# A change to a kernel

A Trainium2 kernel in raw Bass. Each change is traced through the code before it is run; then its result is given, and at the end why.

## The inputs

From the reference program:

~~~python
D_MODEL = 1024
BATCH = 1
SEQ = 1024
DEPTH = 1
DEC_BATCH = 8
DEC_SEQ = 1
PAST_LEN = 2048
PAGE_SIZE = 128
HEAD_DIM = 64
N_HEADS = D_MODEL // HEAD_DIM
N_KV_HEADS = 4
GROUP = N_HEADS // N_KV_HEADS
D_ATTN = N_HEADS * HEAD_DIM
D_KV = N_KV_HEADS * HEAD_DIM
D_RNN = D_MODEL
RNN_BLOCKS = 16
RNN_BLOCK = D_RNN // RNN_BLOCKS
RNN_CONV = 4
RG_C = 8.0
D_FF = ((8 * D_MODEL // 3 + 127) // 128) * 128
FFN_CONV = 3
META_TOKENS = 16
BLOCK = 128
EPS = 1e-6
SB_SCALE = 1.0 / math.sqrt(HEAD_DIM)
SB_BIAS_INIT = -8.0
D_IN = D_ATTN + 2 * D_KV + 2 * D_RNN + 2 * D_MODEL
SPLITS = (D_ATTN, D_ATTN + D_KV, D_ATTN + 2 * D_KV, D_ATTN + 2 * D_KV + D_RNN,
          D_ATTN + 2 * D_KV + 2 * D_RNN)
kernel_name = 'hybrid_stickbreak_rglru_convffn_step'
~~~

The reference program's inputs, by name, type and shape:

~~~text
x_prompt: float32 [1, 1024, 1024]
x_sample: float32 [8, 1, 1024]
cache_k: float32 [1, 160, 128, 4, 64]
cache_v: float32 [1, 160, 128, 4, 64]
page_table: int32 [8, 16]
state_rnn_h: float32 [1, 8, 1024]
state_rnn_conv: float32 [1, 8, 3, 1024]
state_ffn_conv: float32 [1, 8, 2, 5632]
meta_tokens: float32 [16, 1024]
g_mix: float32 [1, 1024]
w_in: float32 [1, 1024, 5632]
sb_bias: float32 [1, 16]
w_rnn_conv: float32 [1, 4, 1024]
b_rnn_conv: float32 [1, 1024]
w_rgate: float32 [1, 16, 64, 64]
b_rgate: float32 [1, 1024]
w_igate: float32 [1, 16, 64, 64]
b_igate: float32 [1, 1024]
rglru_lambda: float32 [1, 1024]
w_out: float32 [1, 1024, 1024]
g_ffn: float32 [1, 1024]
w_up: float32 [1, 1024, 5632]
w_ffn_conv: float32 [1, 3, 5632]
b_ffn_conv: float32 [1, 5632]
w_down: float32 [1, 2816, 1024]
g_final: float32 [1024]
~~~

## The kernel

This version passes the check below. Parts that the changes do not touch are left out, as marked.

~~~python
import concourse.bass as bass
from concourse import mybir
from contextlib import ExitStack
F32, F32R, BF16, I32 = mybir.dt.float32, mybir.dt.float32r, mybir.dt.bfloat16, mybir.dt.int32
ALU, ACT = mybir.AluOpType, mybir.ActivationFunctionType
P = 128
D = 1024
KT = D // P
SEQ, META, DEC = 1024, 16, 8
HD, HEADS, KVH = 64, 16, 4
PROMPT = META + SEQ
FIRST = DEC
LAST = DEC + PROMPT
# ... lines 14 to 23 left out
R_CONVSTATE, R_H0, R_CONVW, R_CONVB, R_BR, R_BI, R_LAM, R_GMIX, R_GFFN, N_ROWS = 0, 24, 32, 36, 37, 38, 39, 40, 41, 42
F_STATE, F_W, F_B, F_ROWS = 0, 16, 19, 20
# ... lines 26 to 29 left out
def nth(turn, per_turn, index, credit=0):
    return turn * per_turn + (index + 1 + credit)
class Chain:
    def __init__(self, eng, sem):
        self.eng, self.sem, self.base, self.n = eng, sem, 0, 0
    def turn(self, base, i, per_turn):
        self.base, self.n = base + i * per_turn, 0
    def mark(self, ins):
        ins.then_inc(self.sem, 1)
        self.n += 1
    def step(self, ins):
        self.mark(ins)
        self.eng.wait_ge(self.sem, self.base + self.n)
# ... lines 43 to 52 left out
def phase_qkv(nc, g, sem):
    ctx = ExitStack()
    with ctx:
        sb = lambda name, shape, dt=F32: ctx.enter_context(nc.sbuf_tensor(name, shape, dt))
# ... lines 57 to 91 left out
        proj_out = sem("a_proj_out")
# ... lines 93 to 99 left out
        act_step = sem("a_act_step")
# ... lines 101 to 104 left out
        with nc.Block() as block:
            @block.sync
            def _(sp):
# ... lines 108 to 143 left out
                for t in range(TILES):
                    sp.wait_ge(kv_out, t + 1)
                    done = kv_stored[t % 4]
# ... lines 147 to 157 left out
                    else:
                        sp.dma_start(g.v_scr[r:r + P, :], kv_tok[:, t % 4, 256:512]).then_inc(done, 16)
                def q_pair(i, last):
                    for s in range(2):
# ... lines 162 to 167 left out
                        for h in range(2):
                            sp.dma_start(g.q_scr[bass.ds(i * 4 + 2 * s + h, 1), :, :].rearrange("a p c -> p (a c)"),
                                         q_stage[HD * h:HD * (h + 1), s, FIRST:LAST]).then_inc(q_stored[s], 16)
# ... lines 171 to 181 left out
            def _(pool):
# ... lines 183 to 195 left out
                pool.memset(g.n_hi[:, :, LAST:COLS].bitcast(F32), 0.0).then_inc(consts, 1)
                pool.memset(g.n_lo[:, :, LAST:COLS].bitcast(F32), 0.0).then_inc(consts, 1)
                def low_part(slot, index):
                    pool.wait_ge(w_hi_ready, index)
                    pool.tensor_tensor(w_lo[:, slot, :, :], w_raw[:, slot, :, :],
                                       w_hi[:, slot, :, :].bitcast(F32), ALU.subtract).then_inc(w_lo_ready, 1)
# ... lines 202 to 205 left out
            def _(act):
                own = Chain(act, act_step)
                act.sem_inc(proj_out, 2)
# ... lines 209 to 219 left out
                def evacuate(bank, index, out, scale):
                    act.wait_ge(proj_done, index + 6)
                    act.activation(out, proj[:, bank, 0:CW], ACT.Copy, scale=scale).then_inc(proj_out, 1)
# ... lines 223 to 227 left out
                for t in range(TILES + 1):
                    if t < TILES:
                        _, nr = token_tile(t)
                        act.wait_ge(meaned, t + 1)
                        act.activation(stat[0:nr, 2, t:t + 1], stat[0:nr, 1, t:t + 1], ACT.Sqrt).then_inc(rooted, 1)
# ... lines 233 to 243 left out
                act.activation(lam[:, 0, :], g.par[:, :, R_LAM], ACT.Abs).then_inc(act_step, 1)
                kv_piece(1)
                act.wait_ge(act_step, 1)
                act.activation(lam[:, 1, :], lam[:, 0, :], ACT.Exp, scale=-1.0).then_inc(lam_exp, 1)
# ... lines 248 to 265 left out
            def _(dve):
                own = Chain(dve, dve_step)
                def mean(t):
                    _, nr = token_tile(t)
                    dve.wait_ge(squared, t + 1)
                    dve.tensor_scalar(stat[0:nr, 1, t:t + 1], stat[0:nr, 0, t:t + 1], 1.0 / D, EPS,
                                      ALU.mult, ALU.add).then_inc(meaned, 1)
                mean(0)
                for t in range(TILES + 2):
                    if t + 1 < TILES:
                        mean(t + 1)
                    if t < TILES:
# ... lines 278 to 280 left out
                        dve.tensor_scalar(x_tok[0:nr, t, :], x_tok[0:nr, t, :], stat[0:nr, 2, t:t + 1], None,
                                          ALU.mult).then_inc(normed, 1)
# ... lines 283 to 287 left out
                    if 1 <= t <= TILES:
# ... lines 289 to 293 left out
                        dve.tensor_tensor(tmp[:, u % 2, :, 0:nr], xt[:, u % 2, :, 0:nr],
                                          g.par[:, :, R_GMIX:R_GMIX + 1].to_broadcast([P, KT, nr]),
                                          ALU.mult).then_inc(scaled, 1)
                    if t >= 2:
# ... lines 298 to 300 left out
                        dve.tensor_tensor(g.n_lo[:, :, c0:c0 + nr], tmp[:, u % 2, :, 0:nr],
                                          g.n_hi[:, :, c0:c0 + nr].bitcast(F32), ALU.subtract).then_inc(lo_ready, 1)
                    if t in (5, 7):
                        n = (t - 5) // 2
                        dve.wait_ge(w_hi_ready, n + 1)
                        dve.tensor_tensor(w_lo[:, n, :, :], w_raw[:, n, :, :], w_hi[:, n, :, :].bitcast(F32),
                                          ALU.subtract).then_inc(w_lo_ready, 1)
# ... lines 308 to 332 left out
                def q_pair(i):
                    for s in range(2):
                        dve.wait_ge(proj_out, nth(i, 6, 12 + 3 * s + 2, 2))
# ... lines 336 to 351 left out
            def _(pe):
                pe.sem_inc(proj_done, 6)
                pe.wait_ge(consts, 3)
                def first_piece(p, k0, k1):
                    j, c = FIRST_PIECES[p]
                    if k0 == 0:
# ... lines 358 to 361 left out
                        pe.wait_ge(proj_out, p + 1)
# ... lines 363 to 387 left out
                def tile(slot, index, first_chunk, base):
                    pe.wait_ge(w_lo_ready, index + 2)
                    for c in range(CHUNKS):
                        n = first_chunk + c
                        pe.wait_ge(proj_out, base + n + 1)
# ... lines 393 to 397 left out
                pe.wait_ge(proj_out, 2 + 12)
# ... lines 399 to 409 left out
QB = 64
# ... lines 411 to 431 left out
def key_blocks(b):
    if b % 2:
        first = META + QB
        return [(m, first + P * (m - 1), P) for m in range(1, (b - 1) // 2 + 1)] + [(0, 0, first)]
# ... lines 436 to 464 left out
CHUNK_ORDER = [(w, c) for w in ("xr", "ga") for c in range(CHUNKS)] + \
    [("gr", 0), ("gr", 1), ("rg", 0), ("rg", 1), ("gr", 2), ("gb", 0), ("rg", 2), ("ig", 0), ("gb", 1), ("ig", 1),
     ("gb", 2), ("ig", 2)]
CHUNK_BANK = (0, 1, 0, 1, 0, 1, 0, 1, 0, 0, 1, 0, 1, 1, 0, 0, 1, 0)
CHUNK_BEFORE = (-1, -2, 0, 1, 2, 3, 4, 5, 6, 8, 7, 9, 10, 12, 11, 14, 13, 15)
CHUNK_NS = len(CHUNK_ORDER)
GATE_FIRST = CHUNK_ORDER.index(("rg", 0))
TILE_LAST = tuple(CHUNK_ORDER.index((w, CHUNKS - 1)) for w in ("xr", "ga", "gr"))
GATE_AT = {10: 8, 11: 9, 13: 12, 14: 13, 15: 15, 16: 17}
EARLY_OUT = {15: (14,)}
def spread():
    pieces = [(n, k) for n, (what, _) in enumerate(CHUNK_ORDER) if what not in ("rg", "ig") for k in range(KT)]
    places, at = [], 0
    for s in range(SLOTS):
        count = 6 if s < 8 or s % 3 == 0 else 5
        here, at = pieces[at:at + count], at + count
        place = []
        for n, k in here:
# ... lines 483 to 485 left out
                place.append((n, k, k + 1))
        places.append(place)
    assert at == len(pieces)
    return places
PLACES = spread()
# ... lines 491 to 502 stand in the diff
        self.g = g
# ... lines 504 to 511 stand in the diff
                self.g.mix[:, bass.ds(i + 1, 1), :].rearrange("p a c -> p (a c)"))
    def act_step(self, act, i, out, in_, func, after=None, **kw):
        if after is not None:
            act.wait_ge(self.tail_act, nth(i, TAIL, after))
# ... lines 516 to 546 stand in the diff
        here, ga = self.views(i)
# ... lines 548 to 576 stand in the diff
    ctx = ExitStack()
    with ctx:
        sb = lambda name, shape, dt=F32: ctx.enter_context(nc.sbuf_tensor(name, shape, dt))
        pb = lambda name, shape: ctx.enter_context(nc.psum_tensor(name, shape, F32))
        w_raw = g.w_raw
        w_hi = sb("b_w_hi", [P, 2, KT, P], F32R)
# ... lines 583 to 590 left out
        bias = sb("b_bias", [P, 1])
        ident_b = sb("b_ident_b", [P, P], BF16)
        w_t = sb("b_w_t", [P, 4, 4, P])
        xr, xc, gr, gb, rg, ig, pc, rc = (branch.xr, branch.xc, branch.gr, branch.gb, branch.rg, branch.ig,
                                          branch.pc, branch.rc)
# ... lines 596 to 626 left out
        proj_out = sem("b_proj_out")
# ... lines 628 to 637 left out
        av_out = sem("b_av_out")
# ... lines 639 to 650 left out
        xc_ready = sem("b_xc_ready")
        act_step = sem("b_act_step")
        dve_step = sem("b_dve_step")
# ... lines 654 to 656 left out
        with nc.Block() as block:
            @block.sync
            def _(sp):
                def load_w(slot, index, col):
                    sp.wait_ge(w_lo_ready, index)
                    sp.dma_start(w_raw[:, slot, :, :], w_view[:, :, bass.ds(col, P)]).then_inc(w_in[slot], 16)
# ... lines 663 to 704 left out
                def turn_loads(i, group, fresh, following):
# ... lines 706 to 712 left out
                    sp.wait_ge(proj_done, nth(i, CHUNK_NS, CHUNK_NS - 1))
# ... lines 714 to 759 left out
            def _(pool):
# ... lines 761 to 765 left out
                for n, (part, value) in enumerate(((gate_w[:, :, :], 0.0), (xc[:, LAST:COLS], 0.0), (zd_wide[:, :, :], 0.0), (spd[:, :, PAGES:PAGES + 1], 0.0))):
                    pool.wait_ge(inits, n + 2)
                    pool.memset(part, value).then_inc(inits, 1)
            @block.scalar
            def _(act):
                own = Chain(act, act_step)
                act.sem_inc(proj_out, 2)
# ... lines 773 to 782 left out
                high_part(0, CHUNK_NS, 16)
                act.preload_act_table_set("natural_log_exp_and_others")
                def score_out(i, s, first):
# ... lines 786 to 788 left out
                    if not first or s >= 2:
                        act.wait_ge(arg_ready, nth(i, SLOTS, s - 2, 1))
                    if not first or s > LAG:
                        act.wait_ge(wt_turned, nth(i, GROUPS, group_of(s - LAG, 0) - 1, GROUPS))
                    if b == 16:
                        act.activation(so[:, 1024:nk], p_z_last, ACT.Abs, bias=bias[:, 0:1])
                        act.activation(zs[:, 1024:nk], p_z_last, ACT.Identity, bias=bias[:, 0:1])
# ... lines 796 to 799 left out
                    own.mark(act.activation(so, pz, ACT.Abs, bias=bias[:, 0:1]))
                    act.activation(zs, pz, ACT.Identity, bias=bias[:, 0:1]).then_inc(z_copied, 1)
                def chunk_out(i, n, first):
                    what, c = CHUNK_ORDER[n]
                    cols = slice(CW * c, CW * (c + 1))
                    if what == "ga":
                        out = g.mix[:, bass.ds(i + 1, 1), cols].rearrange("p a c -> p (a c)")
# ... lines 807 to 815 stand in the diff
                    act.wait_ge(arg_ready, nth(i, SLOTS, s, 1))
                    act.activation(z[:, z_cols(s)], z[:, z_cols(s)], ACT.Exp).then_inc(w_ready, 1)
                def slots(i, first):
# ... lines 819 to 840 stand in the diff
                            own.step(act.activation(softd[:, :, :], softd[:, :, :], ACT.Exp, scale=-1.0))
                            act.activation(softd[:, :, :], softd[:, :, :], ACT.Ln, bias=1.0).then_inc(softd_done, 1)
                        for n in EARLY_OUT.get(s, ()):
                            chunk_out(i, n, first)
                        so = sums[:, soft_cols(s)]
                        act.wait_ge(act_step, own.base + own.n)
                        own.step(act.activation(so, so, ACT.Exp, scale=-1.0))
                        act.activation(so, so, ACT.Ln, bias=1.0).then_inc(soft_done, 1)
# ... lines 849 to 856 stand in the diff
                    assert own.n == 2 * SLOTS + 3
                slots(0, True)
                with act.Fori(1, KT, 1) as i:
                    slots(i, False)
                weights(KT, -2)
                weights(KT, -1)
                act.wait_ge(proj_out, nth(KT, CHUNK_NS, -1, 2))
                branch.act_gates(act, KT - 1)
            @block.vector
            def _(dve):
                own = Chain(dve, dve_step)
                for s, n in ((summed, 2), (arg_ready, 1), (wt_out, 2), (av_out, 1), (att_out, 1), (vd_copied, 1)):
# ... lines 869 to 874 stand in the diff
                def low_part(slot, index):
                    dve.wait_ge(w_hi_ready, index)
                    dve.tensor_tensor(w_lo[:, slot, :, :], w_raw[:, slot, :, :],
                                      w_hi[:, slot, :, :].bitcast(F32), ALU.subtract).then_inc(w_lo_ready, 1)
                low_part(0, 1)
                def turn_out(i, s, n):
                    b, q0, nq, nk = unit(s)
                    q = group_of(s, n)
                    here, rows = len(key_groups(b)[n]), min(nk, P)
                    dve.wait_ge(wt_turned, nth(i, GROUPS, q, GROUPS))
                    dve.wait_ge(av_group, nth(i, GROUPS, w_t_before(q), GROUPS))
                    dve.tensor_copy(w_t[0:rows, W_T_AT[q % GROUPS], 0:here, :],
                                    p_wt[0:rows, p_wt_at(q), 0:here, :]).then_inc(wt_out, 1)
                def values_out(i, s):
# ... lines 889 to 891 left out
                    dve.tensor_copy(g.mix[:, bass.ds(i if s >= 0 else i - 1, 1), FIRST + q0:FIRST + q0 + nq]
# ... lines 893 to 897 left out
                def summing(i, u):
# ... lines 899 to 901 left out
                    dve.tensor_tensor_scan(pos[:, ::-1], so[:, ::-1], pos[:, ::-1], 0.0, ALU.add, ALU.add)\
                       .then_inc(summed, 1)
                def argument(i, u):
                    dve.wait_ge(summed, nth(i, SLOTS, u, 2))
                    dve.tensor_tensor(z[:, z_cols(u)], z[:, z_cols(u)], sums[:, pos_cols(u)],
                                      ALU.subtract).then_inc(arg_ready, 1)
# ... lines 908 to 931 stand in the diff
                            own.step(ins)
                        else:
                            ins.then_inc(xc_ready, 1)
                CONV_STEPS = 8 + 2 + 2
                def decode(i, s):
                    if s == 11:
                        dve.wait_ge(softd_done, nth(i, 1, 0))
                        dve.tensor_tensor(spd[:, :, 0:PAGES], softd[:, :, :], posd[:, :, :],
                                          ALU.add).then_inc(posd_done, 1)
# ... lines 941 to 943 left out
                        dve.tensor_tensor_scan(flat(laterd)[:, 0:n - 1][:, ::-1],
                                               flat(g.page_mask)[:, 0:n - 1][:, ::-1],
                                               flat(spd)[:, 1:n][:, ::-1], 0.0,
                                               ALU.mult, ALU.add).then_inc(laterd_done, 1)
                    if s == 12:
                        dve.wait_ge(td_done, nth(i, 1, 0))
                        dve.tensor_tensor(zd, zd, p_td, ALU.subtract).then_inc(argd_ready, 1)
                def decode_scores_out(i):
                    dve.wait_ge(zd_done, nth(i, 8, 7))
                    dve.tensor_tensor(zd, p_zd, g.bias_all[:, :].unsqueeze(2).to_broadcast([P, HEADS, PAGES]),
                                      ALU.add).then_inc(zd_read, 1)
# ... lines 955 to 959 left out
                def decode_values_out(i):
                    dve.wait_ge(vd_picked, nth(i, 1, -1))
                    dve.sem_inc(passed, 1)
                    for odd in range(2):
                        rows = slice(HD * odd, HD * (odd + 1))
                        last = dve.tensor_copy(g.att_dec[rows, :, bass.ds(i - 1, 1)], p_pick[rows, :].unsqueeze(2))
                    last.then_inc(att_out, 1)
                def slots(i, first):
                    if first:
                        own.turn(0, 0, 0)
                    else:
                        own.turn(-TAIL_STEPS - LATE_STEPS, i, CONV_STEPS + TAIL_STEPS + LATE_STEPS)
                    for s in range(SLOTS):
                        u, v = s - 1, s - LAG
                        groups = len(key_groups(unit(v)[0])) if v >= 0 or not first else 0
                        if v >= 1 or not first:
# ... lines 976 to 982 stand in the diff
                            decode_scores_out(i)
                        if u >= 0 or not first:
                            positive(i, u)
                            summing(i, u)
                        for n in range(min(groups, 2)):
                            turn_out(i, v, n)
                        if u >= 0 or not first:
                            argument(i, u)
                        for n in range(2, groups):
                            turn_out(i, v, n)
                        if s in W_AT:
# ... lines 994 to 999 stand in the diff
                                branch.late(dve, own, i - 1, part)
                        conv(i, s)
                    assert own.n == CONV_STEPS + (0 if first else TAIL_STEPS + LATE_STEPS), own.n
                slots(0, True)
                with dve.Fori(1, KT, 1) as i:
                    slots(i, False)
                own.turn(-TAIL_STEPS - LATE_STEPS, KT, CONV_STEPS + TAIL_STEPS + LATE_STEPS)
                for s in range(LAG + 1):
                    values_out(KT, s - LAG - 1)
                    if s == 1:
                        decode_sum_out(KT)
                    if s == 0:
                        positive(KT, -1)
                        summing(KT, -1)
                        argument(KT, -1)
# ... lines 1015 to 1021 stand in the diff
                own.step(dve.tensor_tensor(g.mix[:, 0:KT - 1, 0:DEC], g.mix[:, 0:KT - 1, 0:DEC],
                                           g.gate_dec[:, 0:KT - 1, :], ALU.add))
            @block.tensor
            def _(pe):
                for s, n in ((proj_done, CHUNK_NS), (qk_done, SLOTS), (wt_turned, GROUPS), (av_group, GROUPS),
                             (page_used, 2)):
# ... lines 1028 to 1030 left out
                def scores(i, s):
# ... lines 1032 to 1035 left out
                    pe.wait_ge(q_arr[Q_AT[s]], 32 * nth(i, len(users), users.index(s)))
# ... lines 1037 to 1135 left out
                def project_piece(i, n, k0, k1):
                    what, c = CHUNK_ORDER[n]
                    if k0 == 0:
                        pe.wait_ge(proj_out, nth(i, CHUNK_NS, CHUNK_BEFORE[n], 2))
                    if what in ("rg", "ig"):
                        if n == GATE_FIRST:
                            pe.wait_ge(xc_ready, nth(i, 1, 0))
# ... lines 1143 to 1146 left out
                        tile = ("xr", "ga", "gr", "gb").index(what)
# ... lines 1148 to 1184 left out
def phase_out(nc, g, branch, sem):
    ctx = ExitStack()
    with ctx:
        sb = lambda name, shape, dt=F32: ctx.enter_context(nc.sbuf_tensor(name, shape, dt))
# ... lines 1189 to 1193 left out
        xn = branch.gr[:, 0:D]
        tmp = branch.rg[:, 0:D].rearrange("p (k c) -> p k c", c=P)
# ... lines 1196 to 1212 left out
        with nc.Block() as block:
            @block.sync
            def _(sp):
                def load_x(t):
# ... lines 1217 to 1219 left out
                    if t < 2:
                        sp.wait_ge(branch.tail_done, KT)
# ... lines 1222 to 1244 left out
            def _(pool):
                for k in range(KT):
                    pool.wait_ge(wo_hi_ready, k + 1)
                    pool.tensor_tensor(wo_lo[:, k, :], wo_raw[:, k % 2, :], wo_hi[:, k, :].bitcast(F32),
                                       ALU.subtract).then_inc(wo_lo_ready, 1)
            @block.scalar
            def _(act):
                def mix_high(k):
                    if k == KT - 1:
                        act.wait_ge(branch.tail_done, KT)
                        act.wait_ge(dec_added, 1)
                    act.activation(g.n_hi[:, k, 0:LAST], g.mix[:, k, 0:LAST], ACT.Copy, scale=0.5).then_inc(mix_hi, 1)
                for k in range(KT):
                    if k == 1:
                        mix_high(0)
                        mix_high(1)
# ... lines 1261 to 1272 stand in the diff
                    c0, nr = token_tile(t)
                    act.wait_ge(added, t + 1)
                    if t:
                        act.wait_ge(squared, t)
                    act.activation(p_junk[0:nr, :], x1[t % 2][0:nr, :], ACT.Square,
                                   accum_out=stat[0:nr, 0, t:t + 1]).then_inc(squared, 1)
                    act.wait_ge(meaned, t + 1)
                    act.activation(stat[0:nr, 2, t:t + 1], stat[0:nr, 1, t:t + 1], ACT.Sqrt).then_inc(rooted, 1)
                    act.wait_ge(scaled, t + 1)
                    r0 = 0 if t else FDEC
                    act.activation(g.n_hi[:, :, c0 + r0:c0 + nr], tmp[:, :, r0:nr], ACT.Copy).then_inc(hi_ready, 1)
            @block.vector
# ... lines 1285 to 1292 stand in the diff
                    dve.wait_ge(mix_hi, k + 1)
                    dve.scalar_tensor_tensor(g.n_lo[:, k, 0:LAST], g.mix[:, k, 0:LAST], 0.5,
                                             g.n_hi[:, k, 0:LAST].bitcast(F32), ALU.mult,
                                             ALU.subtract).then_inc(mix_lo, 1)
                dve.wait_ge(branch.tail_done, KT)
                for t in range(TILES):
# ... lines 1299 to 1301 left out
                    dve.tensor_tensor(x1[t % 2][0:nr, :], p_x1[0:nr, t % 2, :], x1[t % 2][0:nr, :],
                                      ALU.add).then_inc(added, 1)
                    dve.wait_ge(squared, t + 1)
                    dve.tensor_scalar(stat[0:nr, 1, t:t + 1], stat[0:nr, 0, t:t + 1], 1.0 / D, EPS,
                                      ALU.mult, ALU.add).then_inc(meaned, 1)
# ... lines 1307 to 1311 left out
                    dve.tensor_scalar(xn[0:nr, :], x1[t % 2][0:nr, :], stat[0:nr, 2, t:t + 1], None,
                                      ALU.mult).then_inc(normed, 1)
# ... lines 1314 to 1317 left out
                    for to, src, n in ((0, 0, nr),) if t else ((FDEC, 0, DEC), (FTOK, FTOK, nr - FTOK)):
                        last = dve.tensor_tensor(tmp[:, :, to:to + n], p_xt[:, :, src:src + n],
                                                 g.par[:, :, R_GFFN:R_GFFN + 1].to_broadcast([P, KT, n]), ALU.mult)
                    last.then_inc(scaled, 1)
                    dve.wait_ge(hi_ready, t + 1)
                    dve.tensor_tensor(g.n_lo[:, :, c0 + r0:c0 + nr], tmp[:, :, r0:nr],
                                      g.n_hi[:, :, c0 + r0:c0 + nr].bitcast(F32), ALU.subtract).then_inc(lo_ready, 1)
# ... lines 1325 to 1364 left out
def phase_ffn(nc, g, sem):
    ctx = ExitStack()
    with ctx:
        sb = lambda name, shape, dt=F32: ctx.enter_context(nc.sbuf_tensor(name, shape, dt))
# ... lines 1369 to 1407 left out
        with nc.Block() as block:
            @block.sync
            def _(sp):
                def load_up(slot, index, i, u):
                    sp.wait_ge(lo_ready, index)
                    sp.dma_start(w_raw[:, slot, :, :], up_view[:, :, bass.ds(up_col(i, u), P)]).then_inc(w_arr[slot], 16)
                def load_down(slot, index, i, n):
                    sp.wait_ge(lo_ready, index)
                    sp.dma_start(w_raw[:, slot, :, :].rearrange("p k c -> p (k c)"),
                                 g.w_down[0, bass.ds(i * (FPAIR * P) + P * n, P), :]).then_inc(w_arr[slot], 16)
# ... lines 1418 to 1436 left out
            def _(pool):
                pool.sem_inc(lo_ready, 2)
                def low_up(slot, index, raw):
                    pool.wait_ge(hi_up, index)
                    pool.tensor_tensor(w_lo[:, slot, :, :], w_raw[:, raw, :, :],
                                       w_hi[:, slot, :, :].bitcast(F32), ALU.subtract).then_inc(lo_ready, 1)
                def low_down(n, index, raw):
                    pool.wait_ge(hi_down, index)
                    pool.tensor_tensor(wd_lo[:, n, :], w_raw[:, raw, :, :].rearrange("p k c -> p (k c)"),
                                       wd_hi[:, n, :].bitcast(F32), ALU.subtract).then_inc(lo_ready, 1)
# ... lines 1447 to 1457 left out
                for n in range(2):
                    pool.wait_ge(hi_down, 2 * TURNS - 1 + n)
                    pool.tensor_tensor(w_lo[:, n, :, :], w_raw[:, 1 - n, :, :], w_hi[:, n, :, :].bitcast(F32),
                                       ALU.subtract).then_inc(lo_ready, 1)
            @block.scalar
            def _(act):
# ... lines 1464 to 1481 left out
                def gelu(i, n):
                    act.wait_ge(conv_done, nth(i, 4, 2 * n, 2))
                    act.activation(cv[:, 0, FDEC:LAST], cv[:, 0, FDEC:LAST], ACT.Gelu_apprx_tanh).then_inc(gelu_done, 1)
                def high_a(m, n):
                    act.wait_ge(prod_done, nth(m, FPAIR, n, 2))
                    act.activation(a_hi[:, n, FDEC:LAST], prod[:, n, FDEC:LAST], ACT.Copy).then_inc(a_hi_ready, 1)
# ... lines 1488 to 1527 left out
            def _(dve):
# ... lines 1529 to 1532 left out
                def conv(i, u):
# ... lines 1534 to 1536 left out
                    par = fpar[:, bass.ds(tile, 1), :].rearrange("p a r -> p (a r)")
                    own.step(dve.tensor_copy(fp[:, :], par))
                    cw = lambda j: fp[:, F_W + j:F_W + j + 1]
                    cb = fp[:, F_B:F_B + 1]
                    here = g.u_out[:, bass.ds(tile, 1), :].rearrange("p a r -> p (a r)")
# ... lines 1542 to 1550 left out
                    dve.scalar_tensor_tensor(c[:, FTOK:LAST], x[:, FTOK - 2:LAST - 2], cw(0),
                                             c[:, FTOK:LAST], ALU.mult, ALU.add).then_inc(conv_done, 1)
                def gated(i, n):
                    dve.wait_ge(gelu_done, nth(i, FPAIR, n))
                    dve.wait_ge(conv_done, nth(i, 4, 2 * n + 1, 2))
                    dve.tensor_tensor(prod[:, n, FDEC:LAST], cv[:, 0, FDEC:LAST], cv[:, 1, FDEC:LAST],
                                      ALU.mult).then_inc(prod_done, 1)
                    dve.wait_ge(prod_done, nth(i, FPAIR, n, 2))
                def low_a(m):
                    for n in range(FPAIR):
                        dve.wait_ge(a_hi_ready, nth(m, FPAIR, n))
                        dve.tensor_tensor(a_lo[:, n, FDEC:LAST], prod[:, n, FDEC:LAST], a_hi[:, n, FDEC:LAST].bitcast(F32),
                                          ALU.subtract).then_inc(a_lo_ready, 1)
                    dve.wait_ge(a_lo_ready, nth(m, FPAIR, 1, 1))
                def add_down(m, chunks):
                    for n in chunks:
# ... lines 1567 to 1569 left out
                        dve.tensor_tensor(to, to, p_down[:, n % 4, 0:FW], ALU.add).then_inc(down_out, 1)
# ... lines 1571 to 1641 left out
def phase_last(nc, g, sem):
    ctx = ExitStack()
    with ctx:
        sb = lambda name, shape, dt=F32: ctx.enter_context(nc.sbuf_tensor(name, shape, dt))
# ... lines 1646 to 1666 left out
        with nc.Block() as block:
# ... lines 1668 to 1741 left out
            def _(pe):
                for t in range(TILES):
# ... lines 1744 to 1750 left out
                    for n in kept_after(t):
                        src, first, to = kept[n]
# ... lines 1753 to 1768 left out
def hybrid_step(nc, a, o):
    ctx = ExitStack()
    with ctx:
        sb = lambda name, shape, dt=F32: ctx.enter_context(nc.sbuf_tensor(name, shape, dt))
        sem = lambda name: ctx.enter_context(nc.semaphore(name))
# ... lines 1774 to 1776 left out
        g.mix = sb("mix", [P, KT + 1, COLS])
# ... lines 1778 to 1781 left out
        g.par = sb("par", [P, KT, N_ROWS])
        g.rates = sb("rates", [P, 4, KT])
# ... lines 1784 to 1790 left out
        g.h_out = sb("h_out", [P, KT, DEC + 1])
        g.att_dec = sb("att_dec", [P, KT, DEC])
        g.gate_dec = sb("gate_dec", [P, KT, DEC])
# ... lines 1794 to 1801 left out
        with ExitStack() as branch_ctx:
            branch = Branch(nc, branch_ctx, g, sem)
# ... lines 1804 to 1818 left out
def kernel(**inputs):
# ... lines 1820 to 1824 left out
    for name in _INS:
        x = np.ascontiguousarray(inputs[name])
        arrays[f"in_{name}"] = x
        ins[name] = nc.dram_tensor(f"in_{name}", x.shape, mybir.dt.from_np(x.dtype), kind="ExternalInput").ap()
# ... lines 1829 to 1833 left out
~~~

## The check

Each version is built for the chip and then run in the instruction-level simulator with its race detector on. The run must end, and the outputs must be finite and agree with the reference within bounds. A version can fail by a data race, a semaphore race, a deadlock, NaN or inf, wrong values, a read of memory that it has not written, or a refusal by the build. The simulator fills memory that was never written with NaN and refuses most reads of bytes that still belong to an earlier tile. The race detector takes semaphore waits and drains, with what follows from them, as order. Queue order serves between TensorE's matmuls and transposes, except in the row-tile case below; on another engine it does not order a compute instruction's write after an earlier compute instruction's read, whatever the distance. It also counts as data races, when nothing orders them, two engines on one PSUM bank and 32-partition quadrant, reads included; two matmuls from different row tiles of one tiling mode into one bank and quadrant; and two Pool instructions in which different Q7 cores both read or both write the same 16 partitions, the cores being counted from each operand's start partition. A wait on an engine's compute instruction covers its earlier compute instructions. Most reads of SBUF or PSUM bytes last written under another tensor's name are refused, padding included.

## Change 1, to the kernel above

~~~diff
--- before.py
+++ after.py
@@ -491,12 +491,15 @@
 W_AT = (1, 4, 8, 13)
 V_STEPS = {14: (0, 1), 15: (2, 3), 16: (4, 5), 17: (6, 7)}
 PAGES_AT = {**{s + 1: (s + 2,) for s in range(8)}, 14: (10, 11), 15: (12, 13)}
-LATE_AT = {1: (0,), 3: (1,), 4: (2,), 5: (3,), 6: (4,)}
+ACT_LATE_AT = {0: 0, 1: 1, 2: 2, 5: 3}
+LATE_AT = {1: (0,), 3: (1,), 4: (2,), 6: (3,), 8: (4,), 10: (5, 6)}
 def chunks_of(s):
     return [n for n, _, k1 in PLACES[s] if k1 == KT] + ([GATE_AT[s]] if s in GATE_AT else [])
 assert [n for s in range(SLOTS) for n in chunks_of(s)] == list(range(CHUNK_NS))
-T_GR, T_GA, T_GB, T_R, T_I, T_Y, T_SQRT, T_LN, T_A, T_RS, TAIL = range(11)
-TAIL_STEPS, LATE_STEPS = 1, 10
+T_GR, T_GB, T_R, T_GA, T_I, T_Y, T_A, T_LN2, T_LN, T_ROOT, TAIL = range(11)
+S_IN, S_LOG, S_ROOT, S_STATE, STAGES = range(5)
+TAIL_STEPS, LATE_STEPS = 1, 7
+TINY = 1e-18
 class Branch:
     def __init__(self, nc, ctx, g, sem):
         sb = lambda name, shape: ctx.enter_context(nc.sbuf_tensor(name, shape, F32))
@@ -504,8 +507,8 @@
         self.xr, self.xc, self.gr, self.gb, self.rg, self.ig = (
             sb(f"r_{name}", [P, COLS]) for name in ("xr", "xc", "gr", "gb", "rg", "ig"))
         self.pc = sb("r_pc", [P, N_ROWS])
-        self.rc = sb("r_rc", [P, 4])
-        self.gated, self.root_used, self.tail_done = sem("r_gated"), sem("r_root_used"), sem("r_tail_done")
+        self.rc = sb("r_rc", [P, 5])
+        self.gated, self.stage, self.tail_done = sem("r_gated"), sem("r_stage"), sem("r_tail_done")
         self.tail_act = sem("r_tail_act")
     def views(self, i):
         return (self.g.mix[:, bass.ds(i, 1), :].rearrange("p a c -> p (a c)"),
@@ -516,31 +519,34 @@
         act.activation(out, in_, func, **kw).then_inc(self.tail_act, 1)
     def act_gates(self, act, i):
         _, ga = self.views(i)
-        gr, gb, rg = self.gr, self.gb, self.rg
+        gr, gb, rg, ig, rc = self.gr, self.gb, self.rg, self.ig, self.rc
         self.act_step(act, i, gr[:, :], gr[:, :], ACT.Gelu_apprx_tanh)
+        self.act_step(act, i, gb[:, :], gb[:, :], ACT.Tanh, scale=0.5)
+        self.act_step(act, i, rg[:, :], rg[:, :], ACT.Tanh, bias=rc[:, 2:3], scale=0.5)
         self.act_step(act, i, ga, ga, ACT.Tanh, scale=0.5)
-        self.act_step(act, i, gb[:, :], gb[:, :], ACT.Tanh, scale=0.5)
-        self.act_step(act, i, rg[:, :], rg[:, :], ACT.Tanh, bias=self.rc[:, 2:3], scale=0.5)
-    def act_rate(self, act, i):
-        gr, rg, ig, rc = self.gr, self.rg, self.ig, self.rc
         self.act_step(act, i, ig[:, :], ig[:, :], ACT.Tanh, bias=rc[:, 3:4], scale=0.5)
         act.wait_ge(self.gated, nth(i, 1, 0))
         self.act_step(act, i, gr[:, :], rg[:, :], ACT.Tanh, T_R, bias=rc[:, 1:2], scale=rc[:, 1:2])
-    def act_roots(self, act, i):
-        gr = self.gr
-        self.act_step(act, i, self.xr[:, :], gr[:, :], ACT.Sqrt, T_Y, scale=2.0)
         act.preload_act_table_set("natural_log_exp_and_others")
-        self.act_step(act, i, gr[:, :], gr[:, :], ACT.Ln, T_SQRT, bias=1.0)
-    def act_late(self, act, i, s):
-        if s == 0:
-            self.act_step(act, i, self.rg[:, :], self.rg[:, :], ACT.Exp, bias=self.rc[:, 0:1], scale=self.rc[:, 0:1])
-        if s == 1:
-            self.act_step(act, i, self.gr[:, :], self.gr[:, :], ACT.Exp, T_LN, scale=-0.5)
-    def gate(self, dve, own, i):
-        _, ga = self.views(i)
+    def act_late(self, act, i, part):
+        xc, gr, rg, rc = self.xc, self.gr, self.rg, self.rc
+        if part == 0:
+            self.act_step(act, i, rg[:, :], rg[:, :], ACT.Exp, bias=rc[:, 0:1], scale=rc[:, 0:1])
+        if part == 1:
+            act.wait_ge(self.stage, nth(i, STAGES, S_IN))
+            self.act_step(act, i, xc[:, 0:LAST], gr[:, 0:LAST], ACT.Ln, T_Y, bias=rc[:, 4:5], scale=2.0)
+        if part == 2:
+            self.act_step(act, i, gr[:, 0:LAST], gr[:, 0:LAST], ACT.Ln, T_LN2, bias=1.0)
+        if part == 3:
+            act.wait_ge(self.stage, nth(i, STAGES, S_LOG))
+            self.act_step(act, i, gr[:, 0:LAST], gr[:, 0:LAST], ACT.Exp, scale=0.5)
+    def gate(self, dve, i):
         dve.wait_ge(self.tail_act, nth(i, TAIL, T_GB))
         dve.scalar_tensor_tensor(self.gb[:, :], self.gb[:, :], 1.0, self.gr[:, :], ALU.add,
                                  ALU.mult).then_inc(self.gated, 1)
+    def gate_dec(self, dve, own, i):
+        _, ga = self.views(i)
+        dve.wait_ge(self.tail_act, nth(i, TAIL, T_GA))
         own.step(dve.tensor_scalar(self.g.gate_dec[:, bass.ds(i, 1), :].rearrange("p a c -> p (a c)"),
                                    ga[:, 0:DEC], 1.0, None, ALU.add))
     def late(self, dve, own, i, part):
@@ -548,29 +554,34 @@
         g, xr, xc, gr, gb, rg, ig = self.g, self.xr, self.xc, self.gr, self.gb, self.rg, self.ig
         if part == 0:
             dve.wait_ge(self.tail_act, nth(i, TAIL, T_I))
-            own.step(dve.scalar_tensor_tensor(ig[:, :], ig[:, :], 1.0, xc[:, :], ALU.add, ALU.mult))
-            dve.wait_ge(self.tail_act, nth(i, TAIL, T_SQRT))
-            dve.scalar_tensor_tensor(ig[:, :], ig[:, :], 0.5, xr[:, :], ALU.mult, ALU.mult)\
-               .then_inc(self.root_used, 1)
+            dve.scalar_tensor_tensor(ig[:, :], ig[:, :], 1.0, xc[:, :], ALU.add, ALU.mult).then_inc(self.stage, 1)
         if part == 1:
             own.mark(dve.scalar_tensor_tensor(here[:, FIRST:LAST], ga[:, FIRST:LAST], 1.0,
                                               here[:, FIRST:LAST], ALU.add, ALU.mult))
-            dve.wait_ge(self.root_used, nth(i, 1, 0))
-            dve.wait_ge(self.tail_act, nth(i, TAIL, T_RS))
-            own.step(dve.tensor_tensor(ig[:, :], ig[:, :], gr[:, :], ALU.mult))
         if part == 2:
+            dve.wait_ge(self.tail_act, nth(i, TAIL, T_LN))
+            dve.tensor_tensor(gr[:, 0:LAST], xc[:, 0:LAST], gr[:, 0:LAST], ALU.subtract).then_inc(self.stage, 1)
+        if part == 3:
+            dve.wait_ge(self.tail_act, nth(i, TAIL, T_ROOT))
+            dve.wait_ge(self.stage, nth(i, STAGES, S_LOG))
+            dve.scalar_tensor_tensor(ig[:, 0:LAST], ig[:, 0:LAST], 0.5, gr[:, 0:LAST], ALU.mult, ALU.mult)\
+               .then_inc(self.stage, 1)
+        if part == 4:
+            dve.wait_ge(self.stage, nth(i, STAGES, S_ROOT))
             own.mark(dve.tensor_tensor_scan(ig[:, FIRST:LAST], rg[:, FIRST:LAST], ig[:, FIRST:LAST], 0.0,
                                             ALU.mult, ALU.add))
-            own.step(dve.tensor_tensor(rg[:, 0:DEC], rg[:, 0:DEC], self.pc[:, R_H0:R_H0 + DEC], ALU.mult))
+            own.step(dve.tensor_tensor(rg[:, 0:DEC], rg[:, 0:DEC],
+                                       g.par[:, bass.ds(i, 1), R_H0:R_H0 + DEC].rearrange("p a r -> p (a r)"),
+                                       ALU.mult))
             own.step(dve.tensor_tensor(ig[:, 0:DEC], ig[:, 0:DEC], rg[:, 0:DEC], ALU.add))
             own.mark(dve.tensor_copy(g.h_out[:, bass.ds(i, 1), 0:DEC].rearrange("p a c -> p (a c)"),
                                      ig[:, 0:DEC]))
-            own.step(dve.tensor_copy(g.h_out[:, bass.ds(i, 1), DEC:DEC + 1].rearrange("p a c -> p (a c)"),
-                                     ig[:, LAST - 1:LAST]))
-        if part == 3:
+            dve.tensor_copy(g.h_out[:, bass.ds(i, 1), DEC:DEC + 1].rearrange("p a c -> p (a c)"),
+                            ig[:, LAST - 1:LAST]).then_inc(self.stage, 1)
+        if part == 5:
             own.step(dve.tensor_tensor(gb[:, 0:LAST], gb[:, 0:LAST], ig[:, 0:LAST], ALU.mult))
             own.step(dve.tensor_copy(here[:, 0:DEC], gb[:, 0:DEC]))
-        if part == 4:
+        if part == 6:
             dve.tensor_tensor(here[:, FIRST:LAST], gb[:, FIRST:LAST], here[:, FIRST:LAST],
                               ALU.add).then_inc(self.tail_done, 1)
 def phase_mix(nc, g, branch, sem):
@@ -807,9 +818,13 @@
                     else:
                         out = {"xr": xr, "gr": gr, "gb": gb, "rg": rg, "ig": ig}[what][:, cols]
                     if n == 0 and not first:
-                        act.wait_ge(branch.root_used, nth(i, 1, 0) - 1)
-                    if n == 6 and not first:
-                        act.wait_ge(branch.tail_done, nth(i, 1, 0) - 1)
+                        act.wait_ge(xc_ready, nth(i, 1, 0) - 1)
+                    if what in ("gr", "rg", "gb") and c == 0 and not first:
+                        done = {"gr": S_ROOT, "rg": S_STATE}
+                        if what in done:
+                            act.wait_ge(branch.stage, nth(i - 1, STAGES, done[what]))
+                        else:
+                            act.wait_ge(branch.tail_done, nth(i, 1, 0) - 1)
                     act.wait_ge(proj_done, nth(i, CHUNK_NS, n, CHUNK_NS))
                     act.activation(out, p_proj[:, CHUNK_BANK[n], 0:CW], ACT.Copy).then_inc(proj_out, 1)
                 def weights(i, s):
@@ -819,22 +834,21 @@
                     own.turn(0, i, 2 * SLOTS + 3)
                     own.step(act.activation(bias[:, 0:1], g.bias_pair[:, bass.ds(i, 1)], ACT.Copy))
                     for s in range(SLOTS):
+                        if s == 0 and not first:
+                            weights(i, -2)
+                            act.wait_ge(proj_out, nth(i, CHUNK_NS, -1, 2))
+                            branch.act_gates(act, i - 1)
                         score_out(i, s, first)
                         if 2 <= s <= 9:
                             act.wait_ge(page_used, nth(i, 16, s - 2, 2))
                             act.activation(k_t[:, :, :].rearrange("p a c -> p (a c)"), p_kt[:, :],
                                            ACT.Copy).then_inc(kt_out, 1)
-                        if not first or s >= 2:
+                        if s >= 2 or s == 1 and not first:
                             weights(i, s - 2)
                         if s in W_AT:
                             t = W_AT.index(s)
                             high_part((t + 1) % 2, nth(i, CHUNK_NS, CHUNK_NS - 1) if t == 0
                                       else nth(i, CHUNK_NS, TILE_LAST[t - 1], CHUNK_NS), 16 * (nth(i, 2, (0, 1, 1, 2)[t])))
-                        if s == 0 and not first:
-                            act.wait_ge(proj_out, nth(i, CHUNK_NS, -1, 2))
-                            branch.act_gates(act, i - 1)
-                            branch.act_rate(act, i - 1)
-                            branch.act_roots(act, i - 1)
                         if s == 11:
                             act.wait_ge(zd_read, nth(i, 1, 0))
                             own.step(act.activation(softd[:, :, :], zd[:, :, :], ACT.Abs))
@@ -849,8 +863,8 @@
                         for n in chunks_of(s):
                             if n not in EARLY_OUT.get(s, ()):
                                 chunk_out(i, n, first)
-                        if not first:
-                            branch.act_late(act, i - 1, s)
+                        if not first and s in ACT_LATE_AT:
+                            branch.act_late(act, i - 1, ACT_LATE_AT[s])
                         if s == 13:
                             act.wait_ge(argd_ready, nth(i, 1, 0))
                             act.activation(zd[:, :, :], zd[:, :, :], ACT.Exp).then_inc(wd_ready, 1)
@@ -869,6 +883,7 @@
                     dve.sem_inc(s, n)
                 dve.wait_ge(inits, 6)
                 dve.wait_ge(masks, 3)
+                dve.memset(rc[:, 4:5], TINY)
                 for n in range(4):
                     dve.tensor_copy(pick[32 * n:32 * (n + 1), :],
                                     g.ident[32 * n:32 * (n + 1), 32 * n:32 * n + HEADS]).then_inc(masks, 1)
@@ -908,24 +923,24 @@
                 def conv(i, s):
                     cw = lambda j: pc[:, R_CONVW + j:R_CONVW + j + 1]
                     cb = pc[:, R_CONVB:R_CONVB + 1]
-                    if s == 4:
+                    if s == 5:
                         own.mark(dve.tensor_copy(pc[:, :], g.par[:, bass.ds(i, 1), :].rearrange("p a r -> p (a r)")))
-                        own.mark(dve.tensor_copy(rc[:, :], g.rates[:, :, bass.ds(i, 1)].rearrange("p r a -> p (r a)")))
+                        own.mark(dve.tensor_copy(rc[:, 0:4], g.rates[:, :, bass.ds(i, 1)].rearrange("p r a -> p (r a)")))
                         dve.wait_ge(proj_out, nth(i, CHUNK_NS, 2, 2))
                         own.mark(dve.tensor_copy(g.x_out[:, bass.ds(i, 1), 0:DEC].rearrange("p a c -> p (a c)"),
                                                  xr[:, 0:DEC]))
                         own.step(dve.tensor_copy(g.x_out[:, bass.ds(i, 1), DEC:DEC + 3].rearrange("p a c -> p (a c)"),
                                                  xr[:, LAST - 3:LAST]))
                         own.step(dve.tensor_scalar(xc[:, 0:DEC], xr[:, 0:DEC], cw(3), cb, ALU.mult, ALU.add))
+                        own.step(dve.memset(xr[:, FIRST - 3:FIRST], 0.0))
+                        own.step(dve.tensor_scalar(xc[:, FIRST:LAST], xr[:, FIRST:LAST], cw(3), cb,
+                                                   ALU.mult, ALU.add))
+                    if s == 6:
                         for j in range(3):
                             own.step(dve.scalar_tensor_tensor(xc[:, 0:DEC], pc[:, R_CONVSTATE + j:R_CONVSTATE + 24:3],
                                                               cw(j), xc[:, 0:DEC], ALU.mult, ALU.add))
-                    if s == 6:
-                        own.step(dve.memset(xr[:, FIRST - 3:FIRST], 0.0))
-                        own.step(dve.tensor_scalar(xc[:, FIRST:LAST], xr[:, FIRST:LAST], cw(3), cb,
-                                                   ALU.mult, ALU.add))
-                    if s in (7, 8, 9):
-                        j = 9 - s
+                    if s in (6, 7, 9):
+                        j = (6, 7, 9)[::-1].index(s)
                         ins = dve.scalar_tensor_tensor(xc[:, FIRST:LAST], xr[:, FIRST - 3 + j:LAST - 3 + j], cw(j),
                                                        xc[:, FIRST:LAST], ALU.mult, ALU.add)
                         if j:
@@ -976,7 +991,6 @@
                             values_out(i, v - 1)
                         if s == 1 and not first:
                             decode_sum_out(i)
-                            branch.gate(dve, own, i - 1)
                         if s == 4 and not first:
                             decode_values_out(i)
                         if s == 10:
@@ -994,6 +1008,10 @@
                             low_part((W_AT.index(s) + 1) % 2, nth(i, 4, W_AT.index(s) + 1))
                         decode(i, s)
                         if not first:
+                            if s == 0:
+                                branch.gate(dve, i - 1)
+                            if s == 1:
+                                branch.gate_dec(dve, own, i - 1)
                             if s == LAG:
                                 dve.wait_ge(av_out, nth(i, SLOTS, -1, 1))
                             for part in LATE_AT.get(s, ()):
@@ -1015,7 +1033,8 @@
                     for n in range(len(key_groups(unit(s - LAG)[0])) if s < LAG else 0):
                         turn_out(KT, s - LAG, n)
                 decode_values_out(KT)
-                branch.gate(dve, own, KT - 1)
+                branch.gate(dve, KT - 1)
+                branch.gate_dec(dve, own, KT - 1)
                 dve.wait_ge(att_out, KT + 1)
                 own.step(dve.tensor_tensor(g.gate_dec[:, :, :], g.gate_dec[:, :, :], g.att_dec[:, :, :], ALU.mult))
                 dve.wait_ge(branch.tail_done, KT - 1)
@@ -1261,12 +1280,10 @@
                     act.wait_ge(w_arr[k % 2], 16 * (k // 2 + 1))
                     act.activation(wo_hi[:, k, :], wo_raw[:, k % 2, :], ACT.Copy).then_inc(wo_hi_ready, 1)
                     if k == 1:
-                        branch.act_rate(act, KT - 1)
+                        for part in range(3):
+                            branch.act_late(act, KT - 1, part)
                     if k == 2:
-                        branch.act_roots(act, KT - 1)
-                    if k == 3:
-                        for s in range(2):
-                            branch.act_late(act, KT - 1, s)
+                        branch.act_late(act, KT - 1, 3)
                     if 1 <= k < KT - 1:
                         mix_high(k + 1)
                 for t in range(TILES):
@@ -1285,8 +1302,8 @@
             def _(dve):
                 own = Chain(dve, dve_step)
                 for k in range(KT):
-                    if 1 <= k <= 5:
-                        branch.late(dve, own, KT - 1, k - 1)
+                    for part in ((), (0,), (1, 2), (3,), (4,), (5, 6), (), ())[k]:
+                        branch.late(dve, own, KT - 1, part)
                     if k == 5:
                         dve.tensor_tensor(g.mix[:, KT - 1, 0:DEC], g.mix[:, KT - 1, 0:DEC],
                                           g.gate_dec[:, KT - 1, :], ALU.add).then_inc(dec_added, 1)
~~~

### Trace

1. The diff, hunk by hunk.
 - Constants: `LATE_AT` spreads DVE parts 0 to 6 over slots 1, 3, 4, 6, 8, 10. `ACT_LATE_AT` puts four ACT parts at slots 0, 1, 2, 5. The `T_*` indices change, the `S_*` stages and `TINY` are new, and `LATE_STEPS` becomes 7.
 - `Branch`: `rc` grows to 5 columns and `stage` replaces `root_used`.
 - `act_gates`/`act_late`: Sqrt goes; Ln, Ln, Exp work on `xc`, `gr`.
 - `gate` splits off `gate_dec`; `late` becomes seven parts on `ig`, `gr`, `xc`, `rg`, `gb`, `g.mix`.
 - `chunk_out`: new waits before xr, gr, rg, gb are overwritten.
 - ACT `slots`: `weights(i,-2)` and the gates move ahead of `score_out(i,0)`.
 - DVE: `rc[:,4:5]` memset; conv moves to slots 5, 6, 7, 9; gate moves to slot 0.
 - `phase_out`: the last tail is rescheduled.

2. Counts. ACT steps per turn: gr, gb, rg, ga, ig, gr are 0 to 5, Exp rg 6, Ln xc 7, Ln gr 8, Exp gr 9. That is ten, `TAIL` = 10, matching `T_Y` 5, `T_LN2` 7, `T_LN` 8, `T_ROOT` 9. Stage increments: parts 0, 2, 3, 4, so four. DVE own steps: part 1 gives 1, part 4 gives 4, part 5 gives 2, total 7, plus `gate_dec` 1. Conv: 7 at slot 5, 3+1 at slot 6, 1 at slot 7, none at slot 9 (j = 0), total 12 = `CONV_STEPS`. Turn 1 base is -8+20 = 12, turn 2 is 32. The asserts hold.

3. Numbers. With y = tanh(x) and a = exp(-x), 1-a² = 2y/(1+y), so exp(0.5(ln(2y+TINY)-ln(1+y))) is the old root. At y = 0 it is 1e-9, finite. Operands are float32 SBUF tiles, legal for ACT and DVE. `rc[:,4:5]` is written by the DVE memset; ACT reads it after a `stage` wait on a later DVE instruction, which covers the memset.

4. Does moving the gates before `score_out(i,0)` deadlock? ACT stops at `gated` ≥ i (for branch i-1). DVE raises it at the end of slot 0, after `positive(i,-1)`, `turn_out` and `argument`. `weights(i,-2)` now stands before the stop, and the soft parts of slot -1 belong to the previous turn. None of the printed waits DVE meets in slot 0 needs `score_out(i,0)`. PE's slot order is left out; the printed lines show no cycle.

5. Later cross waits. ACT part 1 at slot 1 needs S_IN, raised by DVE at slot 1; DVE needs before that `high_part` at slot 1, which ACT issues earlier. DVE part 2 at slot 4 needs T_LN from ACT slot 2. ACT part 3 at slot 5 needs S_LOG from DVE slot 4. DVE part 3 at slot 6 follows it. No circle.

6. Reuse of buffers. xr chunk 0 waits `xc_ready` ≥ i, the last conv tap of the previous turn. gr chunk 0 waits S_ROOT, the last reader of gr. rg waits S_STATE. gb (n=11) waits `tail_done` ≥ i, and ig (n=13) comes after it. Conv at slot 5 writes `rc[:,0:4]`; part 2 had waited for T_LN, which covers every ACT read of rc. Is the xc write at slot 5 ordered after part 2's read? The `own.step` on the x_out copy waits before xc is written and covers part 2. Closed.

7. Part 1, the shortened one. It was a `mark` followed by two waits and an `own.step` on ig times gr. Now it is only
`own.mark(dve.scalar_tensor_tensor(here[:, FIRST:LAST], ga[:, FIRST:LAST], ...))`.
The removed `own.step` was the wait that confirmed completion of this instruction. Who next writes what it reads? For branch i-1, `here` is mix[i-1] and `ga` is mix[i]. `values_out(i, s)` for s ≥ 0 writes `g.mix[:, bass.ds(i,...), FIRST+q0:...]`, which is mix[i], the same bytes as ga.

8. When does that write come? `values_out(i, v-1)` runs with v = s-LAG, so slot 0's values are written at s = LAG+1. Part 1 stands at s = 3 and needs mix[i-1] complete (`if s == LAG:` waits for the last `av_out`), so LAG ≤ 3; in the passing version ga must also not yet be overwritten, so LAG+1 > 3. Hence LAG = 3, and the write is at slot 4, where `values_out` is the first call.

9. What stands between on DVE? After part 1 at slot 3, `conv(i,3)` emits nothing: its branches are 5, 6, 7, 9. At slot 4 `values_out(i,0)` comes at once; part 2, with its wait on `tail_act`, is after it. Lines 889 to 891 of `values_out` are left out. Could a wait there on PE cover part 1? PE's product for slot 0 rests on `wt_out`, raised by `turn_out(i,0,n)` in DVE slot 3, before part 1. DVE issues nothing between part 1 and `values_out`, so PE cannot have waited on a later DVE instruction. Part 1 raises only `dve_step`, on which the printed lines show only the DVE chain waiting, and `values_out(i, s)` is not passed `own`. So the read of ga and the write into mix[i] have queue order only, which the check does not accept on DVE for a write after an earlier read. The Trainium skill (VectorE: DVE Perf Modes) likewise calls the per-op DRAIN no data-visibility fence.

10. Concretely, i = 1: part 1 at slot 3 reads mix[1][FIRST:LAST], and slot 4 writes mix[1] from FIRST+q0 for nq columns, inside that range. The overlap is certain, on every turn 1 to 7.

11. Phase out: ACT k=1 does mix_high(0), mix_high(1), then parts 0 to 2; DVE k=1 gives S_IN, k=2 does parts 1 and 2, k=3 waits for T_ROOT, given by ACT at k=2. No circle, and there part 1 is followed by part 2's wait with no write of ga.

12. Weighing: counts, stages and values agree, and no deadlock shows in the printed lines. One unordered pair remains, DVE's part 1 read of ga against its own `values_out(i,0)` write, met in the first loop turn. Unless an unseen own-engine wait stands in `values_out`, a data race is the expected report.

Verdict before the run: it fails with a data race (chance of passing: 17 in 100).

### Result

The version failed with a data race.

~~~text
RaceCondition: Single-core race (core 0)
WRITE(mix) without proper synchronization with prior op READ(mix) which is DVE instruction #241, but this WRITE is only synchronized with DVE instructions through #239.
Prior Instruction I-5439 : DVE TensorScalarPtr out=[dt.float32@mix_set:R[DVE_tmp_5437][[9450, 128], [1, 1040]]] in=[dt.float32@mix_set:R[DVE_tmp_5444][[9450, 128], [1, 1040]], 1, dt.float32@mix_set:R[DVE_tmp_5437][[9450, 128], [1, 1040]]] op0=AluOpType.add reverse0=False op1=AluOpType.mult reverse1=False apply_transpose=False is_tensor_scalar_addr=False is_scalar_tensor_tensor=True is_tensor_tensor_scan=False negate_second_output=False  update:S[b_dve_step]++1
Current Instruction I-5448 : DVE TensorCopy out=[dt.float32@mix_set:R[DVE_tmp_5453][[9450, 128], [1, 64]]] in=[dt.float32@b_p_misc_set:[[512, 128], [1, 64]]]  update:S[b_av_out]++1
~~~

## Trying a fix

Steps 7 to 9 found it: READ(mix), DVE instruction #241, is part 1 reading ga; the WRITE is `values_out` (`b_av_out`), synchronized only through #239. Part 1 must supply its own completion wait, so its `own.mark` becomes `own.step`; the count stays the same.

~~~diff
--- before.py
+++ after.py
@@ -557,5 +557,5 @@
             dve.scalar_tensor_tensor(ig[:, :], ig[:, :], 1.0, xc[:, :], ALU.add, ALU.mult).then_inc(self.stage, 1)
         if part == 1:
-            own.mark(dve.scalar_tensor_tensor(here[:, FIRST:LAST], ga[:, FIRST:LAST], 1.0,
+            own.step(dve.scalar_tensor_tensor(here[:, FIRST:LAST], ga[:, FIRST:LAST], 1.0,
                                               here[:, FIRST:LAST], ALU.add, ALU.mult))
         if part == 2:
~~~

The step waits for the increment that part 1 already raises on `b_dve_step`, so slot 4's `values_out` starts after the ga read. `LATE_STEPS` stays 7, no buffer grows, and the wait rests only on earlier DVE work, so it closes no circle. The other shortened parts are covered by later own steps or `stage` waits in the printed lines. The remaining risk is a second race or wrong values, since the first run stopped early. Chance of passing: 86 in 100.

The patched version passed the check.

The pass confirms that waiting for part 1's gating instruction cures the race, and the check reports no second fault; the patched version was not run on a chip. The rewrite stays whole. The same wait could stand at the head of slot 4, before `values_out`; in `phase_out` no printed write of `ga` needs it.

## Why change 1 failed

The check decides: on an engine other than TensorE, queue order does not order a compute instruction's write after an earlier compute instruction's read. Before the change, the `own.step` on `ig` times `gr` also covered the marked instruction. Chip harm is unsettled: the Trainium skill (VectorE: DVE Perf Modes) reports stale same-engine reads after writes, but nothing measured here shows a write overtaking an earlier read.

The trace in hindsight. Step 9 decided it, with steps 7 and 8 behind it; all three hold. Step 8 inferred LAG = 3 from the `if s == LAG:` wait and the passing version, and the message's pair fits it. Steps 4 and 9 leaned on left-out PE lines and the head of `values_out`. The message settles the latter: nothing there ordered the write after the read. The patched version's pass settles, for the simulator, the doubts about deadlock and values in steps 3 to 6 and 11.

To carry over. When a rewrite removes a waiting step that followed an instruction only marked on the same chain, list what that instruction reads and writes, and find the later writes to the bytes it reads and the later accesses to the bytes it writes; the removed wait may have been their only order.
